# A change to a kernel

A Trainium2 kernel in Tile. Each change is traced through the code before it is run; then its result is given, and at the end why.

## The inputs

From the reference program:

~~~python
D_MODEL = 1024
BATCH = 1
SEQ = 512
DEPTH = 2
RWKV_HEADS = 8
RWKV_HEAD_DIM = 64
RWKV_DIM = RWKV_HEADS * RWKV_HEAD_DIM
DECAY_LORA = 64
ICLR_LORA = 64
GATE_LORA = 128
LNX_EPS = 64e-5
MLA_HEADS = 8
QK_NOPE_DIM = 64
QK_ROPE_DIM = 32
V_HEAD_DIM = 64
Q_LORA_RANK = 256
KV_LORA_RANK = 128
ROPE_THETA = 10000.0
Q_BLOCK = 128
NEG_INF = -1e30
FFN_DIM = 2816
CONV_WIDTH = 3
NORM_EPS = 1e-6
MAX_POS_OFFSET = 1024
SHIFT_COLS = 3 * RWKV_DIM + DECAY_LORA + ICLR_LORA + GATE_LORA
MLA_COLS = Q_LORA_RANK + KV_LORA_RANK + QK_ROPE_DIM
GATE_COLS = 2 * D_MODEL
IN_COLS = SHIFT_COLS + MLA_COLS + GATE_COLS
kernel_name = 'hybrid_rwkv7_mla_convffn'
~~~

The reference program's inputs, by name, type and shape:

~~~text
x: float32 [1, 512, 1024]
positions: int32 [1, 512]
attn_norm: float32 [2, 1024]
w_in: float32 [2, 1024, 4256]
mu_shift: float32 [2, 1792]
decay_base: float32 [2, 512]
w_decay_up: float32 [2, 64, 512]
iclr_base: float32 [2, 512]
w_iclr_up: float32 [2, 64, 512]
w_gate_up: float32 [2, 128, 512]
k_k: float32 [2, 512]
k_a: float32 [2, 512]
r_k: float32 [2, 8, 64]
lnx_w: float32 [2, 512]
lnx_b: float32 [2, 512]
w_out_rwkv: float32 [2, 512, 1024]
q_norm: float32 [2, 256]
w_q_up: float32 [2, 256, 768]
kv_norm: float32 [2, 128]
w_kv_up: float32 [2, 128, 1024]
w_out_mla: float32 [2, 512, 1024]
w_out: float32 [2, 1024, 1024]
ffn_norm: float32 [2, 1024]
w_ffn_up: float32 [2, 1024, 5632]
conv_w: float32 [2, 3, 2816]
conv_b: float32 [2, 2816]
w_ffn_down: float32 [2, 2816, 1024]
final_norm: float32 [1024]
~~~

## The kernel

This version passes the check below. Parts that the changes do not touch are left out, as marked.

~~~python
import math
from contextlib import ExitStack, contextmanager
import numpy as np
import concourse.bass as bass
import concourse.tile as tile
from concourse import mybir
F32 = mybir.dt.float32
F32R = mybir.dt.float32r
I32 = mybir.dt.int32
AF = mybir.ActivationFunctionType
ALU = mybir.AluOpType
PSUM = bass.MemoryType.PSUM
DRAM = bass.MemoryType.DRAM
D = 1024
S = 512
DEPTH = 2
HEADS = 8
FFN = 2816
KT = D // 128
FT = FFN // 128
NORM_EPS = 1e-6
LNX_EPS = 64e-5
ATT_SCALE = 96.0 ** -0.5
CDEC = math.exp(-0.5)
VEC = {}
# ... lines 26 to 31 left out
NVEC = _n
C_ID, C_BLK, C_ONE, C_MASK, C_CAUS = 0, 128, 256, 384, 640
C_COL = 1152
COLS = ["invf1", "frac1", "ph1", "sg1", "invf2", "frac2", "ph2", "sg2"]
C_MH = C_COL + len(COLS)
NCONST = C_MH + 32
# ... lines 38 to 53 left out
    inv = np.power(10000.0, -np.arange(0, 32, 2) / 32.0).astype(np.float32)
# ... lines 55 to 63 left out
def _blocks(w):
    k, m = w.shape
    return w.reshape(k // 128, 128, m // 128, 128).transpose(2, 0, 1, 3).reshape(-1, 128, 128)
_W_IN_RWKV = ([np.r_[1664:1792], np.r_[1536:1664]]
              + [np.r_[b + 128 * p:b + 128 * p + 128] for p in range(4) for b in (512, 0, 1024)])
_W_IN_GATE = [np.r_[2208 + 128 * i:2208 + 128 * i + 128] for i in range(16)]
_pe = np.r_[2176:2208]
_sw = np.r_[2192:2208, 2176:2192]
_W_IN_MLA = [np.r_[1792:1920], np.r_[1920:2048], np.r_[2048:2176], np.concatenate([_pe, _pe, _sw, _sw])]
GATES = (range(2, 4), range(4, 6), range(6, 9), range(9, 12), range(12, 16), range(0, 2))
_W_OUT_ORDER = ([(m, k) for m in range(3) for k in range(6)] + [(m, k) for m in range(3) for k in range(6, 8)]
# ... lines 75 to 78 left out
    def tiles(idx):
        if not idx:
            return np.zeros((0, 128, 128), np.float32)
        return _blocks(np.concatenate([w[:, i] for i in idx], axis=1))
    out.append(tiles(_W_IN_RWKV[:2]).reshape(2, 8, 128, 128).transpose(1, 0, 2, 3).reshape(16, 128, 128))
    out.append(tiles([_W_IN_GATE[i] for i in GATES[5]]))
# ... lines 85 to 90 left out
    out.append(tiles([_W_IN_GATE[i] for i in GATES[4]]))
# ... lines 92 to 107 left out
NUNIT = (14 + 1 + 16 + 4 + 2 + 1 + 4 + 4 + 8 + 2 * FT + FT)
NUNITS = DEPTH * NUNIT
HELD = 3
def prep(inputs):
    a = {k: np.asarray(v) for k, v in inputs.items()}
    ws = np.concatenate([_stream(a, l) for l in range(DEPTH)], 0)
    assert ws.shape[0] == NUNITS * 8
    ws = np.ascontiguousarray(ws.reshape(NUNITS, 8, 128, 128).transpose(0, 2, 1, 3)).reshape(NUNITS, 128, 1024)
    vec = np.zeros((128, DEPTH * NVEC), np.float32)
    for l in range(DEPTH):
        for name, (o, n) in VEC.items():
            src = {"mu": "mu_shift"}.get(name, name)
            v = a[src] if src == "final_norm" else a[src][l]
            v = v.reshape(-1)
            if name == "mu":
                v = v[np.concatenate(_W_IN_RWKV)]
            vec[:, l * NVEC + o:l * NVEC + o + n] = v.reshape(n, 128).T
    x = np.ascontiguousarray(a["x"][0].T).reshape(KT, 128, S)
    pos = np.ascontiguousarray(a["positions"].reshape(1, S))
    return {"in_x": x, "in_pos": pos, "in_w": ws, "in_vec": vec, "in_const": _consts()}
def build(ctx, tc, x, pos, wst, vecd, constd, out):
    nc = tc.nc
    V, A, G, PE = nc.vector, nc.scalar, nc.gpsimd, nc.tensor
    def pool(**kw):
        return tc.tile_pool(reuse_waits="tile", **kw)
    cp = ctx.enter_context(pool(name="const", bufs=1))
    wp = ctx.enter_context(pool(name="wts", bufs=2))
    xp = ctx.enter_context(pool(name="xop", bufs=16))
# ... lines 136 to 138 left out
    def accs(name, bufs):
        with pool(name=name, bufs=bufs, space=PSUM) as p:
            accp.append(p)
            yield
            accp.pop()
    dp = ctx.enter_context(pool(name="dram", bufs=1, space=DRAM))
    vec = cp.tile([128, DEPTH * NVEC], F32, name="vec")
    nc.scalar.dma_start(vec, vecd)
    cst = cp.tile([128, NCONST], F32, name="cst")
    ident = cst[:, C_ID:C_ID + 128]
# ... lines 149 to 151 left out
    mhalf = cst[:, C_MH:C_MH + 32]
    col = {n: cst[:, C_COL + i:C_COL + i + 1] for i, n in enumerate(COLS)}
    def vc(l, name, i=0, n=1):
        o = l * NVEC + VEC[name][0] + i
        return vec[:, o:o + n]
    state = {"next": 0}
    ready = []
    def parts(r, hi, lo):
        A.copy(hi, r)
        V.tensor_tensor(lo, r, hi.bitcast(F32), ALU.subtract)
        return hi, lo
    def produce():
        u = state["next"]
        state["next"] = u + 1
        raw = wp.tile([128, 1024], F32, name="raw", tag="raw", bufs=2)
        nc.sync.dma_start(raw, wst[u])
        if u >= NUNITS - HELD:
            tag = "xa" if u < NUNITS - 1 else "xb"
            ready.append([parts(raw[:, c:c + 512], *[xp.tile([128, 512], F32R, name=n, tag=tag, bufs=8)
                                                     for n in ("whi", "wlo")]) for c in (0, 512)])
        else:
            hi, lo = [wp.tile([128, 1024], F32R, name=n, tag=n, bufs=2) for n in ("whi", "wlo")]
            ready.append([parts(raw, hi, lo)])
    def unit():
        while len(ready) < 2 and state["next"] < NUNITS:
            produce()
        return ready.pop(0)
    class Blocks:
        def __init__(self):
            self.cur, self.i = None, 8
        def get(self):
            if self.i == 8:
                self.cur, self.i = unit(), 0
            n = 8 // len(self.cur)
            hi, lo = self.cur[self.i // n]
            c = self.i % n * 128
            self.i += 1
            return hi[:, c:c + 128], lo[:, c:c + 128]
        def whole(self):
            assert self.i == 8
            return unit()[0]
    W = Blocks()
    def mm3(ps, w, xx, first, last):
        PE.matmul(ps, w[0], xx[0], start=first, stop=False)
        PE.matmul(ps, w[0], xx[1], start=False, stop=False)
        PE.matmul(ps, w[1], xx[0], start=False, stop=last)
    def wtile(ops):
        ps = acc()
        for i, o in enumerate(ops):
            mm3(ps, W.get(), o, i == 0, i == len(ops) - 1)
        return ps
    class Part:
        def __init__(self, ops, end):
            self.ops, self.end, self.i, self.ps = ops, end, 0, None
        def go(self, n=8):
            if self.i == 0:
                self.ps = acc()
            for _ in range(min(n, len(self.ops) - self.i)):
                mm3(self.ps, W.get(), self.ops[self.i], self.i == 0, self.i == len(self.ops) - 1)
                self.i += 1
                if self.i == len(self.ops):
                    self.end(self.ps)
    def acc():
        return accp[-1].tile([128, 512], F32, name="acc", tag="acc")
    def split(pool, src, scale, tag, bufs=None):
        hi = pool.tile([128, 512], F32R, name="hi", tag=tag, bufs=bufs)
        lo = pool.tile([128, 512], F32R, name="lo", tag=tag, bufs=bufs)
        if scale is None:
            A.copy(hi, src)
            V.tensor_tensor(lo, src, hi.bitcast(F32), ALU.subtract)
        else:
            A.activation(hi, src, AF.Copy, scale=scale)
            V.scalar_tensor_tensor(lo, src, scale, hi.bitcast(F32), ALU.mult, ALU.subtract)
        return hi, lo
    def xsplit(src, scale, m):
        return split(xp, src, scale, "xa" if m < 4 else "xb", 8)
    def stat():
        return accp[-1].tile([128, 512], F32, name="stat", tag="stat", bufs=2)
    def rsqrt_tok(ps, n, eps, js=range(4), pool=sm, tag="nsq", bufs=1):
        v = rsqrt_col(ps, n, eps, js)
        w = pool.tile([128, 512], F32, name="nw", tag=tag, bufs=bufs)
        a, b = js[0], js[-1] + 1
        A.copy(w[:, 128 * a:128 * b].rearrange("p (j n) -> p j n", n=128),
               v[:, a:b, None].to_broadcast([128, b - a, 128]))
        return w
    def rsqrt_col(ps, n, eps, js=range(4)):
        v = sm.tile([128, 8], F32, name="nv", tag="nv", bufs=2)
        a, b = js[0], js[-1] + 1
        V.tensor_scalar(v[:, a:b], ps[:, a:b], 1.0 / n, eps, ALU.mult, ALU.add)
        G.tensor_tensor(v[:, 4 + a:4 + b], v[:, a:b], mhalf[:, a:b], ALU.pow)
        return v[:, 4:8]
    def spread(w, mul, out, pst, js=range(4)):
        pb = pst()
        for j in js:
            PE.transpose(pb[:, 128 * j:128 * j + 128], w[:, 128 * j:128 * j + 128], ident)
        if out is None:
            return pb
        if mul is None:
            A.copy(out, pb)
        else:
            V.tensor_tensor(out, pb, mul, ALU.mult)
        return out
    def tok_sums(ps, sq, js=range(4)):
        sq = sq if isinstance(sq, list) else [sq]
        for j in js:
            for i, t in enumerate(sq):
                PE.matmul(ps[:, j:j + 1], t[:, 128 * j:128 * j + 128], ones[:, 0:1], start=i == 0, stop=i == len(sq) - 1)
    class Norm:
        def __init__(self, eng=None):
            self.acc, self.eng = None, eng or G
        def add(self, h, hp=None, cols=slice(0, 512)):
            if self.acc is None:
                self.acc = sm.tile([128, 512], F32, name="nacc", tag="nacc", bufs=1)
                A.activation(self.acc, h, AF.Square)
            else:
                sq = hp.tile([128, 512], F32, name="sq", tag="sq", bufs=4) if hp else \
                    sm.tile([128, 512], F32, name="nsq", tag="nsq", bufs=1)
                A.activation(sq[:, cols], h[:, cols], AF.Square)
                self.eng.tensor_tensor(self.acc[:, cols], self.acc[:, cols], sq[:, cols], ALU.add)
        def sums(self, pst=stat):
            ps = pst()
            tok_sums(ps, self.acc)
            self.w = rsqrt_tok(ps, float(D), NORM_EPS)
        def rstd(self, pst=stat):
            return spread(self.w, None, sm.tile([128, 512], F32, name="rstd", tag="rstd", bufs=1), pst)
    def last_sums(nrm, sq, js):
        ps = stat()
        tok_sums(ps, [nrm.acc, sq], js)
        return rsqrt_tok(ps, float(D), NORM_EPS, js, pool=xp, tag="xb", bufs=8)
# ... lines 281 to 302 left out
    gate_d = dp.tile([16, 128, 512], F32, name="gate_d")
    rgate_d = dp.tile([4, 128, 512], F32, name="rgate_d")
    bl_d = dp.tile([4, 128, 512], F32, name="bl_d")
    rope_d = dp.tile([2, 128, 512], F32, name="rope_d")
    h_d = dp.tile([KT, 128, 512], F32, name="h_d")
    der = []
    def derive():
        for l in range(DEPTH):
            d = cp.tile([128, 40], F32, name=f"der{l}")
            V.tensor_scalar(d[:, 0:4], vc(l, "decay_base", 0, 4), 0.5, None, ALU.mult)
            V.tensor_scalar(d[:, 4:8], vc(l, "iclr_base", 0, 4), 0.5, None, ALU.mult)
            V.tensor_scalar(d[:, 8:12], vc(l, "k_k", 0, 4), -1.0, None, ALU.mult)
            V.tensor_scalar(d[:, 12:16], vc(l, "k_a", 0, 4), 0.5, None, ALU.mult)
            V.tensor_scalar(d[:, 16:20], vc(l, "k_a", 0, 4), -0.5, 1.0, ALU.mult, ALU.add)
            V.tensor_scalar(d[:, 20:34], vc(l, "mu", 0, 14), -1.0, 1.0, ALU.mult, ALU.add)
            der.append(d)
    def load_x(hp):
        hs = []
        ops = []
        for m in range(KT):
            if m % 4 == 0:
                raw, hi, lo = [wp.tile([128, 1024], F32R if n != "raw" else F32, name=n, tag=n, bufs=2)
# ... lines 325 to 329 left out
            h = hp.tile([128, 512], F32, name="h", tag="h", bufs=8)
# ... lines 331 to 340 left out
    def mixer(l, ops, nrm, wks):
        with ExitStack() as mx:
            wk = wks.enter_context(pool(name=f"wk{l}", bufs=1))
            AM = wk.tile([128, 8, 8, 128], F32, name="AM")
            AR = [wk.tile([128, 8, 128], F32, name=f"AR{p}") for p in range(4)]
            BT = [wk.tile([128, 8, 128], F32, name=f"BT{p}") for p in range(4)]
            Z = wk.tile([128, 4, 2, 512], F32, name="Z")
            PC = wk.tile([128, 8, 4], F32, name="PC")
            AMu = AM.rearrange("p h (c e) n -> p (h c) (e n)", e=2)
            with pool(name=f"ta{l}", bufs=2) as ta, pool(name=f"pa{l}", bufs=2, space=PSUM) as pa, \
                    accs(f"accA{l}", 3):
                def T(name):
                    return ta.tile([128, 512], F32, name=name, tag="T", bufs=7)
                def TL(name):
                    return ta.tile([128, 520], F32, name=name, tag="TL", bufs=3)
                def mtile():
                    return pa.tile([128, 512], F32, name="m", tag="m", bufs=5)
                def shifted(idx, name, ps=None):
                    if ps is None:
                        ps = wtile(ops)
                    cur = ta.tile([128, 512], F32, name="cur", tag="cur", bufs=2)
                    V.tensor_tensor(cur, ps, rstd, ALU.mult)
                    o = ta.tile([128, 512], F32, name=name, tag="sh", bufs=6)
                    A.activation(o, cur, AF.Copy, scale=der[l][:, 20 + idx:21 + idx])
                    V.scalar_tensor_tensor(o[:, 1:512], cur[:, 0:511], vc(l, "mu", idx), o[:, 1:512], ALU.mult, ALU.add)
                    return o
                d0 = ta.tile([128, 520], F32, name="d0", bufs=1)
                nc.sync.dma_start(d0, constd[:, C_D1:C_D1 + 520])
                def gate(i, pool=ta):
                    ps = wtile(ops)
                    gg = pool.tile([128, 512], F32, name="gg", tag="gg", bufs=2)
                    V.tensor_tensor(gg, ps, rstd, ALU.mult)
                    gate_out(i, gg)
                def gate_end(i, gg):
                    V.tensor_tensor(gg, gg, rstd, ALU.mult)
                    gate_out(i, gg)
                def gate_out(i, gg):
                    A.activation(gg, gg, AF.Tanh, scale=0.5)
                    nc.sync.dma_start(gate_d[i], gg)
                raws = []
                def raw_end(ps):
                    gg = ta.tile([128, 512], F32, name="gg", tag="gg", bufs=2)
                    A.copy(gg, ps)
                    raws.append(gg)
# ... lines 385 to 405 left out
                for p in range(4):
                    ps = mtile()
                    mm3(ps, [w[:, 512 + 128 * p:640 + 128 * p] for w in lor], gh, True, True)
                    gt = ta.tile([128, 512], F32, name="gt", tag="gg", bufs=2)
# ... lines 410 to 413 left out
                for j in range(2):
                    t = ta.tile([128, 512], F32R, name=f"lw{j}", bufs=1)
                    G.tensor_copy(t, lor[j][:, 0:512].bitcast(F32))
                    lw.append(t)
                def pair(p):
# ... lines 419 to 434 left out
                    L = TL("L")
# ... lines 436 to 439 left out
                    P = z
# ... lines 441 to 455 left out
                    n8 = ta.tile([128, 16], F32, name="n8", bufs=2)
# ... lines 457 to 468 left out
                    BK = ta.tile([128, 8, 128], F32, name="BK", tag="BK", bufs=2)
# ... lines 470 to 476 left out
                    BKb = ta.tile([128, 8, 128], F32, name="BKb", tag="BK", bufs=2)
# ... lines 478 to 533 left out
            def sc(name="sc"):
                return pb.tile([128, 512], F32, name=name, tag="sc", bufs=2)
            def xyt():
                return pb.tile([128, 2, 512], F32, name="xy", tag="xy")
            def rows(c):
                return (64, 0) if c % 2 == 0 else (0, 64)
            order = ExitStack()
            order.enter_context(tc.manual_schedule(engines={PE.engine}))
            with pool(name=f"ti{l}", bufs=2) as ti:
                DX = ti.tile([128, 32, 32], F32, name="DX", tag="dx", bufs=1)
                X = ti.tile([128, 32, 32], F32, name="X", bufs=1)
                T11 = ti.tile([128, 32, 32], F32, name="T11", bufs=1)
# ... lines 546 to 549 left out
                for s in range(1, 31):
                    tm = ti.tile([128, 256], F32, name="tm", tag="tm", bufs=2)
# ... lines 552 to 557 left out
                T22 = ti.tile([128, 32, 32], F32, name="T22", tag="dx", bufs=1)
                V.transpose(T22.rearrange("p u t -> p t u"), X)
                def back(e):
                    for r0, c0, hf in quad:
                        if (r0 < 64) == bool(e):
                            A.copy(AMu[r0:r0 + 32, :, c0:c0 + 32], T22[r0:r0 + 32])
                back(0)
                tabs = []
                for i in range(2):
                    t = ti.tile([128, 512], F32, name="tab", bufs=2)
# ... lines 568 to 570 left out
                def lat_end(ps):
                    i = len(lat)
                    o = (tl if i < 3 else ti).tile([128, 512], F32, name=f"lat{i}", bufs=1)
                    V.tensor_tensor(o, ps, rstd, ALU.mult)
                    lat.append(o)
                    if i < 3:
                        sq.append(ti.tile([128, 512], F32, name="lsq", tag="lsq", bufs=3))
                        A.activation(sq[i], o, AF.Square)
                def a_ak_v(i):
                    ps = xyt()
                    for hd in range(8):
                        for e in range(2):
                            ur, vr = rows(e)
                            PE.matmul(ps[ur:ur + 64, e, 64 * hd:64 * hd + 64], AM[vr:vr + 64, hd, 2 * i + e, ur:ur + 64],
                                      Z[vr:vr + 64, i, e, 64 * hd:64 * hd + 64], start=True, stop=True, tile_position=(vr, ur))
                    for e in range(2):
                        ur, vr = rows(e)
                        A.copy(Z[ur:ur + 64, i, e, :], ps[ur:ur + 64, e, :])
                def lsum(i, t, n):
                    ssq = sc()
                    tok_sums(ssq, t)
                    return rsqrt_tok(ssq, n, NORM_EPS, pool=ti, tag="lsq", bufs=3)
                def gpart(i):
                    def end(ps):
                        gg = tl.tile([128, 512], F32, name="gg", tag="gg", bufs=2)
                        V.tensor_tensor(gg, ps, rstd, ALU.mult)
                        gate_out(i, gg)
                    return Part(ops, end)
# ... lines 599 to 606 left out
                kp = tl.tile([128, 512], F32, name="kp", bufs=1)
                k2 = ti.tile([128, 512], F32, name="k2", tag="lsq", bufs=3)
# ... lines 609 to 611 left out
                rq = tl.tile([128, 512], F32, name="rq", bufs=1)
                spread(w0, tabs[1], rq, sc)
                a_ak_v(1)
                rk = ti.tile([128, 512], F32, name="rk", tag="lsq", bufs=3)
                spread(w1, None, rk, sc)
                V.scalar_tensor_tensor(lat[2], lat[2], vc(l, "kv_norm"), rk, ALU.mult, ALU.mult)
                parts4[4].go(4)
# ... lines 619 to 624 left out
                for b in range(2):
                    ps = sc()
                    for u in range(16 * b, 16 * b + 16):
                        for r0, c0 in half:
                            PE.matmul(ps[r0 + 32:r0 + 64, 32 * (u % 16):32 * (u % 16) + 32],
                                      AMu[r0:r0 + 32, u, c0 + 32:c0 + 64], T11[r0:r0 + 32, u, :],
                                      start=True, stop=True, tile_position=(r0, r0 + 32))
                    Q = ti.tile([128, 16, 32], F32, name="Q", tag="Q", bufs=2)
                    for r0, c0 in half:
# ... lines 634 to 636 left out
                for b in range(2):
                    ps = sc()
                    for u in range(16 * b, 16 * b + 16):
                        for r0, c0 in half:
                            PE.matmul(ps[r0:r0 + 32, 32 * (u % 16):32 * (u % 16) + 32], Qs[b][r0 + 32:r0 + 64, u % 16, :],
                                      T22[r0 + 32:r0 + 64, u, :], start=True, stop=True, tile_position=(r0 + 32, r0))
                    pss.append(ps)
                for r0, c0 in half:
                    for b in range(2):
                        (V.tensor_copy if b else A.copy)(AMu[r0:r0 + 32, 16 * b:16 * b + 16, c0 + 32:c0 + 64],
                                                         pss[b][r0:r0 + 32, :].rearrange("p (u s) -> p u s", s=32))
                back(1)
                parts4[6].go(2)
            with pool(name=f"tb{l}", bufs=2) as tb:
                def MT(name, tag, bufs=3):
                    return tb.tile([128, 512], F32, name=name, tag=tag, bufs=bufs)
                oops = []
                def attention(yops, ow):
                    while parts4[7].i < 8:
                        parts4[6 if parts4[6].i < 8 else 7].go(1)
                        yield
                    qops = [split(xp, lat[i], vc(l, "q_norm", i), "xa", 8) for i in range(2)]
                    kvop = split(xp, lat[2], None, "xa", 8)
                    wkv = W.whole()
                    lk = []
                    for j in range(2):
                        t = tb.tile([128, 512], F32R, name=f"lk{j}", bufs=1)
                        G.tensor_copy(t, wkv[j][:, 0:512].bitcast(F32))
                        lk.append(t)
                    Vt = tb.tile([128, 4, 512], F32, name="Vt", bufs=1)
                    for b in range(4):
                        ps = acc()
                        for j, (a, w) in enumerate(((0, 0), (1, 0), (0, 1))):
                            PE.matmul(ps, kvop[a][:, 128 * b:128 * b + 128], wkv[w][:, 512:1024], start=j == 0, stop=j == 2)
                        A.copy(Vt[:, b, :], ps)
                        yield
                    qs, ks = {}, {}
                    def project(p):
                        psk = acc()
                        mm3(psk, [w[:, 128 * p:128 * p + 128] for w in lk], kvop, True, True)
                        ks[p] = []
                        for hh in range(2):
                            K = MT("K", "qk", 8)
                            A.copy(K[0:64, :], psk[64 * hh:64 * hh + 64, :])
                            G.tensor_copy(K[64:128, :], kp[64:128, :])
                            ks[p].append(K)
                        yield
                        qs[p] = []
                        for hh in range(2):
                            psq = acc()
                            for j in range(2):
                                mm3(psq, W.get(), qops[j], j == 0, j == 1)
                                if j == 0:
                                    yield
                            q = MT("q", "qk", 8)
                            V.tensor_tensor(q, psq, rq, ALU.mult)
                            qs[p].append(q)
                            yield
                    Ps, PTs, po = {}, {}, {}
                    def scores(p, b):
                        n = 128 * (b + 1)
                        sps = [sc(), sc()]
                        for hh in range(2):
                            PE.matmul(sps[hh][:, 0:n], qs[p][hh][:, 128 * b:128 * b + 128], ks[p][hh][:, 0:n],
                                      start=True, stop=True)
                        Ps[p, b] = []
                        for hh in range(2):
                            P = MT("P", "P", 4)
                            mn = tb.tile([128, 4], F32, name="mn", bufs=6)
                            V.tensor_tensor_reduce(out=P[:, 0:n], in0=sps[hh][:, 0:n],
                                                   in1=cst[:, C_CAUS + 512 - n:C_CAUS + 512], scale=-ATT_SCALE,
                                                   scalar=1e30, op0=ALU.add, op1=ALU.min, accum_out=mn[:, 0:1])
                            A.activation(P[:, 0:n], P[:, 0:n], AF.Exp, bias=mn[:, 0:1], scale=-1.0, accum_out=mn[:, 1:2])
                            V.reciprocal(mn[:, 2:3], mn[:, 1:2])
                            A.activation(P[:, 0:n], P[:, 0:n], AF.Copy, scale=mn[:, 2:3])
                            Ps[p, b].append(P)
                    def turned(p, b, hh):
                        n = 128 * (b + 1)
                        pt = pb.tile([128, 512], F32, name="pt", tag="pt")
                        for kb in range(b + 1):
                            PE.transpose(pt[:, 128 * kb:128 * kb + 128], Ps[p, b][hh][:, 128 * kb:128 * kb + 128], ident)
                        PT = MT("PT", "PT", 4)
                        (A.copy if b % 2 else V.tensor_copy)(PT[:, 0:n], pt[:, 0:n])
                        PTs.setdefault((p, b), []).append(PT)
                    def values(p, b):
                        if b == 0:
                            po[p] = pb.tile([128, 512], F32, name="po", tag="po")
                        for kb in range(b + 1):
                            for hh in range(2):
                                hd = 2 * p + hh
                                PE.matmul(po[p][64 * hh:64 * hh + 64, 128 * b:128 * b + 128], Vt[:, kb, 64 * hd:64 * hd + 64],
                                          PTs[p, b][hh][:, 128 * kb:128 * kb + 128], start=kb == 0, stop=kb == b,
                                          tile_position=(0, 64 * hh))
                        if b == 3:
                            oops.append(split(xp, po[p], None, "xb", 8))
                    yield from project(0)
                    steps = [(p, b) for p in range(4) for b in range(4)]
                    for t in range(18):
                        if t < 16:
                            p, b = steps[t]
                            if b == 0:
                                extra = project(p + 1) if p < 3 else ow()
                            scores(p, b)
                            yield
                        for _ in range(2 if b < 3 else 3):
                            if next(extra, 0) is None:
                                yield
                        if 0 < t < 17:
                            turned(*steps[t - 1], 0)
                        if t > 1:
                            values(*steps[t - 2])
                        if 0 < t < 17:
                            yield
                            turned(*steps[t - 1], 1)
                        yield
                yops = []
                def ow():
                    for part in firsts:
                        for _ in range(4):
                            part.go(1)
                            yield
                def ow_end(ps):
                    m = len(gas)
                    ga = AM[:, m, 0:4, :].rearrange("p c n -> p (c n)")
                    nc.sync.dma_start(ga, gate_d[m])
                    V.scalar_tensor_tensor(ga, ga, 1.0, ps, ALU.add, ALU.mult)
                    gas.append(ga)
                gas = []
                firsts = [Part(yops, ow_end) for _ in range(4)]
                att = attention(yops, ow)
                def filler(n):
                    for _ in range(n):
                        next(att, None)
                St = [None]
                for c in range(8):
                    i, e = divmod(c, 2)
                    ur, vr = rows(c)
                    xy = xyt()
                    if c:
                        for p in range(4):
                            for hh in range(2):
                                k0 = 64 * hh
                                PE.matmul(xy[ur:ur + 64, hh, 64 * p:64 * p + 64], AR[p][k0:k0 + 64, c, ur:ur + 64],
                                          St[c][k0:k0 + 64, p, :], start=True, stop=True, tile_position=(k0, ur))
                        xs = tl.tile([128, 4, 2, 64], F32, name="xs", bufs=1)
                        V.tensor_tensor(xs[ur:ur + 64], xy[ur:ur + 64, :, 0:256].rearrange("p h (q i) -> p q h i", i=64),
                                        Z[ur:ur + 64, i, e, :].rearrange("p (q h i) -> p q h i", h=2, i=64), ALU.add)
                        xs = xs.rearrange("p q h i -> p (q h) i")
                        filler(2)
                    else:
                        xs = Z[:, i, e, :].rearrange("p (h i) -> p h i", i=64)
                    for hd in range(8):
                        PE.matmul(xy[ur:ur + 64, hd % 2, 256 + 64 * (hd // 2):320 + 64 * (hd // 2)], AM[ur:ur + 64, hd, c, ur:ur + 64],
                                  xs[ur:ur + 64, hd, :], start=True, stop=True, tile_position=(ur, ur))
                    V.tensor_copy(Z[ur:ur + 64, i, e, :].rearrange("p (q h i) -> p q h i", h=2, i=64),
                                  xy[ur:ur + 64, :, 256:512].rearrange("p h (q i) -> p q h i", i=64))
                    filler(2)
                    if c < 7:
                        for p in range(4):
                            for hh in range(2):
                                hd = 2 * p + hh
                                PE.matmul(xy[64 * hh:64 * hh + 64, 0, 64 * p:64 * p + 64], BT[p][:, c, 64 * hh:64 * hh + 64],
                                          Z[:, i, e, 64 * hd:64 * hd + 64], start=True, stop=True, tile_position=(0, 64 * hh))
                        Sn = tl.tile([128, 4, 64], F32, name="St", tag="St", bufs=7)
                        ps = xy[:, 0, 0:256].rearrange("p (q i) -> p q i", i=64)
                        if c:
                            tmp = tl.tile([128, 4, 64], F32, name="tmp", tag="tmp", bufs=1)
                            G.tensor_tensor(tmp, St[c], PC[:, c, :, None].to_broadcast([128, 4, 64]), ALU.mult)
                            V.tensor_tensor(Sn, ps, tmp, ALU.add)
                        else:
                            V.tensor_copy(Sn, ps)
                        St.append(Sn)
                        filler(1)
                def chunk_out(i):
                    xy = xyt()
                    for p in range(4):
                        for e, hh in ((0, 0), (1, 1), (0, 1), (1, 0)):
                            c = 2 * i + e
                            ur, vr = rows(e)
                            k0 = 64 * hh
                            if c:
                                PE.matmul(xy[vr:vr + 64, hh, 64 * p:64 * p + 64], AR[p][k0:k0 + 64, c, vr:vr + 64],
                                          St[c][k0:k0 + 64, p, :], start=p == 0, stop=False, tile_position=(k0, vr))
                    for hh in range(2):
                        for p in range(4):
                            for e in range(2):
                                c = 2 * i + e
                                ur, vr = rows(e)
                                hd = 2 * p + hh
                                PE.matmul(xy[vr:vr + 64, hh, 64 * p:64 * p + 64], AM[:, hd, c, vr:vr + 64],
                                          Z[:, i, e, 64 * hd:64 * hd + 64], start=c == 0 and p == 0, stop=p == 3,
                                          tile_position=(0, vr))
                    A.copy(Z[:, i, 0, :].rearrange("p (q h i) -> p q h i", h=2, i=64),
                           xy[:, :, 0:256].rearrange("p h (q i) -> p q h i", i=64))
                def group_norm(i):
                    Y = Z[:, i, 0, :].rearrange("p (h i) -> p h i", i=64)
                    s2 = Z[:, i, 1, :].rearrange("p (h i) -> p h i", i=64)
                    mu = tb.tile([128, 24], F32, name="mu", bufs=4)
                    V.tensor_reduce(mu[:, 0:8], Y, mybir.AxisListType.X, ALU.add)
                    V.tensor_scalar(mu[:, 0:8], mu[:, 0:8], 1.0 / 64, None, ALU.mult)
                    V.tensor_tensor(Y, Y, mu[:, 0:8, None].to_broadcast([128, 8, 64]), ALU.subtract)
                    A.activation(s2, Y, AF.Square)
                    V.tensor_reduce(mu[:, 8:16], s2, mybir.AxisListType.X, ALU.add)
                    V.tensor_scalar(mu[:, 8:16], mu[:, 8:16], 1.0 / 64, LNX_EPS, ALU.mult, ALU.add)
                    G.tensor_tensor(mu[:, 16:24], mu[:, 8:16], mhalf[:, 0:8], ALU.pow)
                    return mu[:, 16:24]
                def group_scale(i, gr):
                    Y = Z[:, i, 0, :].rearrange("p (h i) -> p h i", i=64)
                    G.tensor_tensor(Y, Y, gr[:, :, None].to_broadcast([128, 8, 64]), ALU.mult)
                def yop(ps, p):
                    for i in range(4):
                        PE.transpose(ps[:, 128 * i:128 * i + 128], Z[:, i, 0, 128 * p:128 * p + 128], ident)
                    bl = tb.tile([128, 512], F32, name="bl", tag="yl", bufs=2)
                    nc.sync.dma_start(bl, bl_d[p])
                    gt = tb.tile([128, 512], F32, name="rg", tag="yl", bufs=2)
                    nc.sync.dma_start(gt, rgate_d[p])
                    V.scalar_tensor_tensor(bl, ps, vc(l, "lnx_w", p), bl, ALU.mult, ALU.add)
                    V.tensor_tensor(bl, bl, gt, ALU.mult)
                    yops.append(split(xp, bl, None, "xa", 8))
                for i in range(4):
                    chunk_out(i)
                    filler(2)
                grs = []
                for i in range(4):
                    grs.append(group_norm(i))
                for i, gr in enumerate(grs):
                    group_scale(i, gr)
                filler(6)
                for p in range(0, 4, 2):
                    ps = xyt()
                    yop(ps[:, 0, :], p)
                    yop(ps[:, 1, :], p + 1)
                    filler(2)
                for _ in att:
                    pass
# ... lines 872 to 874 left out
                for m in range(4, KT):
                    ow_end(wtile(yops))
        return oops, gas
    for l in range(DEPTH):
        if l == 0:
# ... lines 880 to 883 left out
        wks = ExitStack()
        oops, gas = mixer(l, ops, nrm, wks)
        with pool(name=f"h{l + 1}", bufs=8, side="right") as hp, accs(f"accC{l}", 6):
            with pool(name=f"mg{l}", bufs=16, side="right") as mp:
                mops = []
                gbs = []
                for m in range(KT + 1):
                    if m < KT:
                        pb = wtile(oops)
                        gb = mp.tile([128, 512], F32, name="gb", tag="gl", bufs=4)
                        nc.sync.dma_start(gb, gate_d[8 + m])
                        V.scalar_tensor_tensor(gb, gb, 1.0, pb, ALU.add, ALU.mult)
                        V.tensor_tensor(gb, gb, gas[m], ALU.add)
                        gbs.append(gb)
                    if m:
                        mops.append(split(mp, gbs[m - 1], 0.5, "mop", 16))
                wks.close()
                hs, fops = [], []
                nrm = Norm()
                outs = {}
                for m, k in _W_OUT_ORDER:
# ... lines 905 to 910 left out
                    res = mp.tile([128, 512], F32, name="res", tag="gl", bufs=4)
                    nc.sync.dma_start(res, x[m] if l == 0 else h_d[m])
                    h = hp.tile([128, 512], F32, name="h", tag="h", bufs=8)
                    V.tensor_tensor(h, ps, res, ALU.add)
# ... lines 915 to 917 left out
            with pool(name=f"ff{l}", bufs=44) as fp:
                hops = []
                first = []
                with tc.manual_schedule(engines={PE.engine}):
                    first.append(wtile(fops))
                    for n in range(3):
                        part = Part(fops, first.append)
                        part.go(4 if n == 0 else 8)
                        if n == 0:
                            nrm.sums()
                            part.go(4)
                            rstd = nrm.rstd()
                for i in range(FT):
                    pg = first[2 * i] if i < 2 else wtile(fops)
                    u = fp.tile([128, 528], F32, name="u", tag="ft", bufs=7)
                    V.memset(u[:, 0:2], 0.0)
                    V.tensor_tensor(u[:, 2:514], pg, rstd, ALU.mult)
                    c = fp.tile([128, 528], F32, name="c", tag="ft", bufs=7)
                    cc = c[:, 0:512]
                    A.activation(cc, u[:, 2:514], AF.Identity, bias=vc(l, "conv_b", i), scale=vc(l, "conv_w", 2 * FT + i))
                    V.scalar_tensor_tensor(cc, u[:, 1:513], vc(l, "conv_w", FT + i), cc, ALU.mult, ALU.add)
                    V.scalar_tensor_tensor(cc, u[:, 0:512], vc(l, "conv_w", i), cc, ALU.mult, ALU.add)
                    A.activation(cc, cc, AF.Gelu)
                    G.tensor_tensor(cc, cc, rstd, ALU.mult)
                    pv = first[2 * i + 1] if i < 2 else wtile(fops)
                    V.tensor_tensor(cc, cc, pv, ALU.mult)
                    hops.append(split(fp, cc, None, "hid", 44))
                nrm = Norm(V)
                nops = []
                last = l + 1 == DEPTH
                for m in range(KT - last):
                    ps = wtile(hops)
                    V.tensor_tensor(hs[m], hs[m], ps, ALU.add)
                    nrm.add(hs[m])
                    if last:
                        A.activation(hs[m], hs[m], AF.Copy, scale=vc(l, "final_norm", m))
                    else:
                        nops.append(xsplit(hs[m], vc(l + 1, "attn_norm", m), m))
                        nc.sync.dma_start(h_d[m], hs[m])
                ops = nops
                if last:
                    m = KT - 1
                    ws = [W.get() for _ in range(FT)]
                    with tc.manual_schedule(engines={PE.engine}):
                        for f in range(2):
# ... lines 963 to 965 left out
                            for k in range(FT):
                                mm3(ps[:, c], ws[k], [o[:, c] for o in hops[k]], k == 0, k == FT - 1)
                                if f and k == 3:
                                    rs0 = last_sums(nrm, sq, range(2))
                                if f and k == 12:
                                    rs0 = spread(rs0, None, None, stat, range(2))
                            V.tensor_tensor(hs[m][:, c], hs[m][:, c], ps[:, c], ALU.add)
                            sq = sm.tile([128, 512], F32, name="sq7", tag="nsq", bufs=1)
                            A.activation(sq[:, c], hs[m][:, c], AF.Square)
                            A.activation(hs[m][:, c], hs[m][:, c], AF.Copy, scale=vc(l, "final_norm", m))
                        tk = [[acc(), acc()] for _ in js]
                        def turn(i):
                            for j in range(2):
                                PE.transpose(tk[j][i // 4][:, 128 * (i % 4):128 * (i % 4) + 128],
                                             hs[i][:, 256 + 128 * j:384 + 128 * j], ident)
                        for i in range(6):
                            turn(i)
# ... lines 983 to 990 left out
                    for j in range(2):
                        for i in range(2):
                            o = fp.tile([128, 528], F32, name="o", tag="ft", bufs=7)[:, 0:512]
                            if i:
                                A.activation(o, tk[j][i], AF.Copy, scale=v[:, 2 + j:3 + j])
                            else:
                                V.tensor_scalar(o, tk[j][i], v[:, 2 + j:3 + j], None, ALU.mult)
                            nc.sync.dma_start(out[1][:, 1024 * j + 512 * i:1024 * j + 512 * i + 512], o)
def kernel(**inputs):
    import concourse.bacc as _bacc
    import concourse.tile as _tile
    from concourse.bass_utils import run_bass_kernel_spmd as _run
    arrays = prep(inputs)
    nc = _bacc.Bacc("TRN2", target_bir_lowering=False, num_devices=1, dynamic_dma_scratch_size=1024)
    args = [nc.dram_tensor(n, a.shape, mybir.dt.from_np(a.dtype), kind="ExternalInput").ap() for n, a in arrays.items()]
    args.append(nc.dram_tensor("out_0_dram", (2, 128, 2048), F32, kind="ExternalOutput").ap())
    with _tile.TileContext(nc) as tc:
# ... lines 1008 to 1015 left out
~~~

## The check

Each version is built for the chip and then run in the instruction-level simulator with its race detector on. The run must end, and the outputs must be finite and agree with the reference within bounds. A version can fail by a data race, a semaphore race, a deadlock, NaN or inf, wrong values, a read of memory that it has not written, or a refusal by the build. The simulator fills memory that was never written with NaN and refuses most reads of bytes that still belong to an earlier tile. Tile gives a tile its slot at its first write; tiles of one tag take their slots in the order in which the code first writes them, while other ready work may be reordered; a deadlock over slots is found when the kernel is built.

## Change 1, to the kernel above

~~~diff
--- before.py
+++ after.py
@@ -676,7 +676,7 @@
                         mm3(psk, [w[:, 128 * p:128 * p + 128] for w in lk], kvop, True, True)
                         ks[p] = []
                         for hh in range(2):
-                            K = MT("K", "qk", 8)
+                            K = MT("K", "qk", 7)
                             A.copy(K[0:64, :], psk[64 * hh:64 * hh + 64, :])
                             G.tensor_copy(K[64:128, :], kp[64:128, :])
                             ks[p].append(K)
@@ -688,11 +688,11 @@
                                 mm3(psq, W.get(), qops[j], j == 0, j == 1)
                                 if j == 0:
                                     yield
-                            q = MT("q", "qk", 8)
+                            q = MT("q", "qk", 7)
                             V.tensor_tensor(q, psq, rq, ALU.mult)
                             qs[p].append(q)
                             yield
-                    Ps, PTs, po = {}, {}, {}
+                    Ps, PTs, po, sums = {}, {}, {}, {}
                     def scores(p, b):
                         n = 128 * (b + 1)
                         sps = [sc(), sc()]
@@ -700,15 +700,17 @@
                             PE.matmul(sps[hh][:, 0:n], qs[p][hh][:, 128 * b:128 * b + 128], ks[p][hh][:, 0:n],
                                       start=True, stop=True)
                         Ps[p, b] = []
+                        if b == 0:
+                            sums[p] = tb.tile([128, 16], F32, name="ls", bufs=2)
                         for hh in range(2):
                             P = MT("P", "P", 4)
-                            mn = tb.tile([128, 4], F32, name="mn", bufs=6)
+                            mn = tb.tile([128, 1], F32, name="mn", bufs=6)
+                            j = 2 * b + hh
                             V.tensor_tensor_reduce(out=P[:, 0:n], in0=sps[hh][:, 0:n],
                                                    in1=cst[:, C_CAUS + 512 - n:C_CAUS + 512], scale=-ATT_SCALE,
                                                    scalar=1e30, op0=ALU.add, op1=ALU.min, accum_out=mn[:, 0:1])
-                            A.activation(P[:, 0:n], P[:, 0:n], AF.Exp, bias=mn[:, 0:1], scale=-1.0, accum_out=mn[:, 1:2])
-                            V.reciprocal(mn[:, 2:3], mn[:, 1:2])
-                            A.activation(P[:, 0:n], P[:, 0:n], AF.Copy, scale=mn[:, 2:3])
+                            A.activation(P[:, 0:n], P[:, 0:n], AF.Exp, bias=mn[:, 0:1], scale=-1.0,
+                                         accum_out=sums[p][:, j:j + 1])
                             Ps[p, b].append(P)
                     def turned(p, b, hh):
                         n = 128 * (b + 1)
@@ -728,7 +730,20 @@
                                           PTs[p, b][hh][:, 128 * kb:128 * kb + 128], start=kb == 0, stop=kb == b,
                                           tile_position=(0, 64 * hh))
                         if b == 3:
-                            oops.append(split(xp, po[p], None, "xb", 8))
+                            o = MT("o", "R", 2)
+                            A.copy(o, po[p])
+                            V.tensor_tensor(o, o, inv[p], ALU.mult)
+                            oops.append(split(xp, o, None, "xb", 8))
+                    inv = {}
+                    def inverse(p):
+                        V.reciprocal(sums[p][:, 8:16], sums[p][:, 0:8])
+                        r = MT("r", "R", 2)
+                        G.tensor_copy(r.rearrange("p (j i) -> p j i", i=64), sums[p][:, 8:16, None].to_broadcast([128, 8, 64]))
+                        return r
+                    def inverse_rows(p, r):
+                        inv[p] = pb.tile([128, 512], F32, name="pt", tag="pt")
+                        for b in range(4):
+                            PE.transpose(inv[p][:, 128 * b:128 * b + 128], r[:, 128 * b:128 * b + 128], ident)
                     yield from project(0)
                     steps = [(p, b) for p in range(4) for b in range(4)]
                     for t in range(18):
@@ -743,11 +758,18 @@
                                 yield
                         if 0 < t < 17:
                             turned(*steps[t - 1], 0)
-                        if t > 1:
+                        if t > 1 and t % 4 != 1:
                             values(*steps[t - 2])
+                        elif t > 4:
+                            late = steps[t - 2]
                         if 0 < t < 17:
                             yield
                             turned(*steps[t - 1], 1)
+                        if t and t % 4 == 0:
+                            r = inverse(t // 4 - 1)
+                        if t > 1 and t % 4 == 1:
+                            inverse_rows(t // 4 - 1, r)
+                            values(*late)
                         yield
                 yops = []
                 def ow():
@@ -767,6 +789,45 @@
                 def filler(n):
                     for _ in range(n):
                         next(att, None)
+                def chunk_out(i):
+                    ps = [sc("co"), sc("co")]
+                    begun = set()
+                    def put(e, hh, p, w, x, pos, last):
+                        ur, vr = rows(e)
+                        PE.matmul(ps[hh][vr:vr + 64, 64 * p:64 * p + 64], w, x, start=(e, hh) not in begun, stop=last,
+                                  tile_position=(pos, vr))
+                        begun.add((e, hh))
+                    for p in range(4):
+                        for e, hh in ((0, 0), (1, 1), (0, 1), (1, 0)):
+                            c, k0 = 2 * i + e, 64 * hh
+                            vr = rows(e)[1]
+                            if c:
+                                put(e, hh, p, AR[p][k0:k0 + 64, c, vr:vr + 64], St[c][k0:k0 + 64, p, :], k0, False)
+                    for hh in range(2):
+                        for p in range(4):
+                            for e in range(2):
+                                vr = rows(e)[1]
+                                hd = 2 * p + hh
+                                put(e, hh, p, AM[:, hd, 2 * i + e, vr:vr + 64], Z[:, i, e, 64 * hd:64 * hd + 64], 0,
+                                    p == 3)
+                    for hh in range(2):
+                        A.copy(Z[:, i, 0, :].rearrange("p (q h i) -> p q h i", h=2, i=64)[:, :, hh, :],
+                               ps[hh][:, 0:256].rearrange("p (q i) -> p q i", i=64))
+                def group_norm(i):
+                    Y = Z[:, i, 0, :].rearrange("p (h i) -> p h i", i=64)
+                    s2 = Z[:, i, 1, :].rearrange("p (h i) -> p h i", i=64)
+                    mu = tb.tile([128, 24], F32, name="mu", bufs=4)
+                    V.tensor_reduce(mu[:, 0:8], Y, mybir.AxisListType.X, ALU.add)
+                    V.tensor_scalar(mu[:, 0:8], mu[:, 0:8], 1.0 / 64, None, ALU.mult)
+                    V.tensor_tensor(Y, Y, mu[:, 0:8, None].to_broadcast([128, 8, 64]), ALU.subtract)
+                    A.activation(s2, Y, AF.Square)
+                    V.tensor_reduce(mu[:, 8:16], s2, mybir.AxisListType.X, ALU.add)
+                    V.tensor_scalar(mu[:, 8:16], mu[:, 8:16], 1.0 / 64, LNX_EPS, ALU.mult, ALU.add)
+                    G.tensor_tensor(mu[:, 16:24], mu[:, 8:16], mhalf[:, 0:8], ALU.pow)
+                    return mu[:, 16:24]
+                def group_scale(i, gr):
+                    Y = Z[:, i, 0, :].rearrange("p (h i) -> p h i", i=64)
+                    G.tensor_tensor(Y, Y, gr[:, :, None].to_broadcast([128, 8, 64]), ALU.mult)
                 St = [None]
                 for c in range(8):
                     i, e = divmod(c, 2)
@@ -782,7 +843,12 @@
                         V.tensor_tensor(xs[ur:ur + 64], xy[ur:ur + 64, :, 0:256].rearrange("p h (q i) -> p q h i", i=64),
                                         Z[ur:ur + 64, i, e, :].rearrange("p (q h i) -> p q h i", h=2, i=64), ALU.add)
                         xs = xs.rearrange("p q h i -> p (q h) i")
-                        filler(2)
+                        if c in (2, 4, 6):
+                            chunk_out(c // 2 - 1)
+                            gr = group_norm(c // 2 - 1)
+                            group_scale(c // 2 - 1, gr)
+                        else:
+                            filler(2)
                     else:
                         xs = Z[:, i, e, :].rearrange("p (h i) -> p h i", i=64)
                     for hd in range(8):
@@ -807,42 +873,6 @@
                             V.tensor_copy(Sn, ps)
                         St.append(Sn)
                         filler(1)
-                def chunk_out(i):
-                    xy = xyt()
-                    for p in range(4):
-                        for e, hh in ((0, 0), (1, 1), (0, 1), (1, 0)):
-                            c = 2 * i + e
-                            ur, vr = rows(e)
-                            k0 = 64 * hh
-                            if c:
-                                PE.matmul(xy[vr:vr + 64, hh, 64 * p:64 * p + 64], AR[p][k0:k0 + 64, c, vr:vr + 64],
-                                          St[c][k0:k0 + 64, p, :], start=p == 0, stop=False, tile_position=(k0, vr))
-                    for hh in range(2):
-                        for p in range(4):
-                            for e in range(2):
-                                c = 2 * i + e
-                                ur, vr = rows(e)
-                                hd = 2 * p + hh
-                                PE.matmul(xy[vr:vr + 64, hh, 64 * p:64 * p + 64], AM[:, hd, c, vr:vr + 64],
-                                          Z[:, i, e, 64 * hd:64 * hd + 64], start=c == 0 and p == 0, stop=p == 3,
-                                          tile_position=(0, vr))
-                    A.copy(Z[:, i, 0, :].rearrange("p (q h i) -> p q h i", h=2, i=64),
-                           xy[:, :, 0:256].rearrange("p h (q i) -> p q h i", i=64))
-                def group_norm(i):
-                    Y = Z[:, i, 0, :].rearrange("p (h i) -> p h i", i=64)
-                    s2 = Z[:, i, 1, :].rearrange("p (h i) -> p h i", i=64)
-                    mu = tb.tile([128, 24], F32, name="mu", bufs=4)
-                    V.tensor_reduce(mu[:, 0:8], Y, mybir.AxisListType.X, ALU.add)
-                    V.tensor_scalar(mu[:, 0:8], mu[:, 0:8], 1.0 / 64, None, ALU.mult)
-                    V.tensor_tensor(Y, Y, mu[:, 0:8, None].to_broadcast([128, 8, 64]), ALU.subtract)
-                    A.activation(s2, Y, AF.Square)
-                    V.tensor_reduce(mu[:, 8:16], s2, mybir.AxisListType.X, ALU.add)
-                    V.tensor_scalar(mu[:, 8:16], mu[:, 8:16], 1.0 / 64, LNX_EPS, ALU.mult, ALU.add)
-                    G.tensor_tensor(mu[:, 16:24], mu[:, 8:16], mhalf[:, 0:8], ALU.pow)
-                    return mu[:, 16:24]
-                def group_scale(i, gr):
-                    Y = Z[:, i, 0, :].rearrange("p (h i) -> p h i", i=64)
-                    G.tensor_tensor(Y, Y, gr[:, :, None].to_broadcast([128, 8, 64]), ALU.mult)
                 def yop(ps, p):
                     for i in range(4):
                         PE.transpose(ps[:, 128 * i:128 * i + 128], Z[:, i, 0, 128 * p:128 * p + 128], ident)
@@ -853,15 +883,9 @@
                     V.scalar_tensor_tensor(bl, ps, vc(l, "lnx_w", p), bl, ALU.mult, ALU.add)
                     V.tensor_tensor(bl, bl, gt, ALU.mult)
                     yops.append(split(xp, bl, None, "xa", 8))
-                for i in range(4):
-                    chunk_out(i)
-                    filler(2)
-                grs = []
-                for i in range(4):
-                    grs.append(group_norm(i))
-                for i, gr in enumerate(grs):
-                    group_scale(i, gr)
-                filler(6)
+                chunk_out(3)
+                group_scale(3, group_norm(3))
+                filler(10)
                 for p in range(0, 4, 2):
                     ps = xyt()
                     yop(ps[:, 0, :], p)
@@ -1001,7 +1025,7 @@
     import concourse.tile as _tile
     from concourse.bass_utils import run_bass_kernel_spmd as _run
     arrays = prep(inputs)
-    nc = _bacc.Bacc("TRN2", target_bir_lowering=False, num_devices=1, dynamic_dma_scratch_size=1024)
+    nc = _bacc.Bacc("TRN2", target_bir_lowering=False, num_devices=1, dynamic_dma_scratch_size=512)
     args = [nc.dram_tensor(n, a.shape, mybir.dt.from_np(a.dtype), kind="ExternalInput").ap() for n, a in arrays.items()]
     args.append(nc.dram_tensor("out_0_dram", (2, 128, 2048), F32, kind="ExternalOutput").ap())
     with _tile.TileContext(nc) as tc:
~~~

### Trace

1. Hunks in order.
- `K` and `q`: tag "qk" goes from 8 to 7 slots.
- `scores`: new tile `ls` [128,16] (bufs 2) at b == 0; `mn` shrinks to [128,1]; the Exp sum goes to column `2*b+hh` of `ls`; per-tile normalisation is removed.
- `values` at b == 3: new `o` (tag "R", 2 slots), multiplied by PSUM `inv[p]`.
- New `inverse` (`r`, tag "R") and `inverse_rows` (PSUM tag "pt").
- Step loop: `values` of b == 3 is deferred behind `inverse_rows`.
- `chunk_out` moves to two "sc" tiles; `chunk_out`, `group_norm`, `group_scale` are called at c = 2, 4, 6.
- Tail: `chunk_out(3)`, `filler(10)`.
- DMA scratch 1024 to 512.

2. Tag "qk" with 7 slots. `project(0)` writes K0, K1, q0, q1 (4 slots). In the t loop `extra = project(p + 1)` is advanced 2, 2, 2, 3 times over b = 0..3. `project` yields five times: after the K pair, after j == 0 and after q for each hh.
- t = 0: call 1 writes K0', K1' (tiles 5, 6); call 2 issues mm3 for j = 0.
- t = 1: call 3 writes q0' (tile 7); call 4 issues mm3 j = 0 into the second `psq`.
- t = 2: call 5 issues mm3 j = 1 and writes q1' (tile 8) with `V.tensor_tensor(q, psq, rq, ALU.mult)`. Call 6 returns the default 0.

Does tile 8 find a slot? K0, K1, q0, q1 are all read again by `scores(0, 3)` at t = 3, through `qs[p][hh][:, 128 * b:...]` and `ks[p][hh][:, 0:n]`. Tiles 5 to 7 live until t = 7. Eight tiles are live at t = 2 in code order, which matches the old count of 8. So the q1' write must be held until a matmul of `scores(0, 3)` has finished.

3. Is the held write a cycle? It is, if the t = 3 score matmuls depend on anything behind the q1' write. `tc.manual_schedule(engines={PE.engine})` names only PE; Vector work may be reordered. PE work ahead of `scores(0, 3)` in code order, after the q1' write:
- `turned(0,1,0)`, `values(0,0)`, `turned(0,1,1)`: these use "pt", "PT", "po", "P". Their copies (`A.copy` for b odd, `V.tensor_copy` for b even) carry no "qk" tag and do not read q1'.
- RWKV chunk matmuls and the Vector ops between them, wherever they fall: none has the tag "qk".
- The `sc()` slots for `scores(0, 3)` are freed by reads that are traced before the q1' write.
- `psq` holds one "acc" slot while q1' is held. Between t = 2 and t = 3 no `acc()` is requested: the generator is exhausted, and `project(2)` first asks at t = 4, after `scores(1, 0)`.

The next "qk" write after q1' is K0'' at t = 4, so the tag order adds no edge. With the Vector queue free to place the q1' write later, `scores(0,3)` hh = 0 completes, K0 and q0 are released, and q1' is written before `scores(1, 0)` needs it. No cycle follows from these lines. For p = 1, 2 the pattern repeats at t = 6, 10. At p = 3 `extra` is `ow()` with no "qk" tile. A residual risk remains, since the wait now crosses engines.

4. Filler count against `yops`. Old calls before the first `yop`: c = 0 gives 3, c = 1..6 give 5 each, c = 7 gives 4, total 37; then 8 + 6 = 51. New: three `filler(2)` vanish, 31, plus 10 = 41, plus 2 between the `yop` pairs = 43. Fewer calls means attention is traced later relative to `yop`, so `ow()` (first run at t = 12) still finds `yops` full, and the kvop/qops "xa" reads come later.

5. Tag "xa", 8 slots. `qops` takes 4, `kvop` 2; earlier `ops` hold 8 until the gate parts end. `yops` needs 8 more. `qops` is last read in `project(3)`, at t = 10. Where is attention at call 41? The first while loop's yield count depends on left-out lines (599 to 636); call it g. Then 4 Vt yields and 5 for `project(0)`. Yields per t: t = 0 has 1 + 2 + 1 = 4; t = 1 has 5; t = 2 has 1 + 1 + 2 = 4; t = 3 has 3; the next two groups give 5, 5, 4, 3. The last `qops` read (call 5 at t = 10) comes after 16 + 17 + 5 + 5 + 1 = 44 yields, plus 9 + g: call 54 + g. `kvop` is last read at t = 8's first call, after 33 + 1 yields: call 44 + g.

In the old code the `yop`s sit after calls 51 and 53, also before 54 + g. So `yops` splits already waited for "xa" slots in the passing version; the question is what changed. All `yop` PE transposes need only `xyt()`; `ps` is freed by the `bl` ops. Tag "yl" has 2 slots: `bl`, `gt` of p = 0. `bl` is released only after its `split`, which needs two "xa" slots: 8 − 6 = 2 are free, so yop 0 completes. Yop 1 gets "yl", consumes `ps[:, 1, :]`, and its split is held for kvop's slots.

6. Second pair, after call 43. `ps = xyt()` is available, since yop 1 has read its half. Yop 2: `bl` takes the slot freed by yop 1's `gt`; its `gt` needs yop 1's `bl`, held on "xa". `ps` stays live, but attention's later PE work uses "acc", "sc", "pt", "po", not "xy". `project(3)` proceeds, frees kvop then qops, and the splits drain. The same shape of wait existed before; no PE instruction ahead of `project(3)` depends on it.

7. `inverse` timing. t = 4: `sums[0]` columns 0..7 were written at t = 0..3; `sums[1]` takes the second slot. t = 5: `late = steps[3]`; `turned(0,3,1)` was done at t = 4. `inv[0]` takes "pt" after the PT copy of `turned(1,0,1)` and is read in `values(0,3)`. At t = 17, `elif t > 4` sets `steps[15]`, `r` comes from t = 16. "R": `r` and `o`, 2 slots. `po[0]` is released by `A.copy(o, po[p])` before `values(1,0)` at t = 6.

8. Layout. `r[token, 64*(2b+hh)+i]`; block b is columns 128b..128b+128, transposed to row 64·hh+i, column token. This matches `po[64*hh.., 128*b..]`. One PSUM input in `V.tensor_tensor(o, o, inv[p])`; GpSimd touches only SBUF.

9. `chunk_out`. Each hh has its own bank; `start` falls on the first write per (e, hh), in disjoint quadrants. For c = 0 the first write is the AM matmul at p = 0; later p find cleared bits and overwrite. The Trainium skill, "PSUM — Partial Sum Buffer", allows this for disjoint columns. A bank sees row position 64·hh, then full 128-row matmuls, as before. At c = 2, `Z[:, 0]` and `St[1]` are final, and the loop does not read `Z[:, 0]` again. Two "sc" slots: earlier score tiles are released by reduces already traced.

10. Space: "qk" −2 KiB, "R" +4 KiB, "ls" +128 B, scratch −512 B; the total cannot be formed. No printed DMA uses GpSimd.

11. Weighing. Values, first writes and PSUM flags close. The riskiest point is the q1' write at t = 2 with seven slots; it closes through the release by `scores(0, 3)`, which depends on nothing behind it, provided Vector work is reordered around it. A slot deadlock ranks first among possible faults, lack of SBUF space second. The forecast is a pass.

Verdict before the run: it passes the check (chance of passing: 58 in 100).

### Result

The version passed the check. It also gave the right result on a Trainium2 chip.

## Why change 1 passed

A near version failed with a data race:

~~~text
PsumBankConflict: PSUM bank conflict (core 0): PE WRITE(co_2358) and the earlier PE WRITE(co_2358) both use PSUM bank 3, partitions 64-95, and nothing orders them: the earlier instruction is PE instruction #1257 and engine PE is only synchronized with PE instructions through #1245. PSUM collision: two Tensor Engine matmuls from different row tiles (stationary operands at SBUF partitions 64 and 0, tiling mode 64x64) write the same PSUM bank quadrant (partitions 64-127 and 64-127) without ordering. The PE array runs different row tiles of one tiling mode concurrently; on trn2 this is NRT error 1004 (PSUM_COLLISION) at 4 or more fp32 columns per matmul and silently wrong sums at 1-2 columns.
[cut]
~~~

From that version to this one:

~~~diff
--- before.py
+++ after.py
@@ -791,11 +791,11 @@
                         next(att, None)
                 def chunk_out(i):
-                    ps = sc("co").rearrange("p (h n) -> p h n", h=2)
+                    ps = [sc("co"), sc("co")]
                     begun = set()
                     def put(e, hh, p, w, x, pos, last):
                         ur, vr = rows(e)
-                        PE.matmul(ps[vr:vr + 64, hh, 64 * p:64 * p + 64], w, x, start=e not in begun, stop=last,
+                        PE.matmul(ps[hh][vr:vr + 64, 64 * p:64 * p + 64], w, x, start=(e, hh) not in begun, stop=last,
                                   tile_position=(pos, vr))
-                        begun.add(e)
+                        begun.add((e, hh))
                     for p in range(4):
                         for e, hh in ((0, 0), (1, 1), (0, 1), (1, 0)):
@@ -810,7 +810,8 @@
                                 hd = 2 * p + hh
                                 put(e, hh, p, AM[:, hd, 2 * i + e, vr:vr + 64], Z[:, i, e, 64 * hd:64 * hd + 64], 0,
-                                    hh == 1 and p == 3)
-                    A.copy(Z[:, i, 0, :].rearrange("p (q h i) -> p q h i", h=2, i=64),
-                           ps.rearrange("p h (q i) -> p q h i", i=64))
+                                    p == 3)
+                    for hh in range(2):
+                        A.copy(Z[:, i, 0, :].rearrange("p (q h i) -> p q h i", h=2, i=64)[:, :, hh, :],
+                               ps[hh][:, 0:256].rearrange("p (q i) -> p q i", i=64))
                 def group_norm(i):
                     Y = Z[:, i, 0, :].rearrange("p (h i) -> p h i", i=64)
~~~

The fragile place is the first loop of `chunk_out`. `put` issues 64×64 matmuls at `tile_position=(pos, vr)` with `pos = k0 = 64 * hh`. The pairs (1, 1) and (1, 0) both have e = 1, so vr = 64: both write partitions 64 to 127, one from row tile 64 and one from row tile 0.

The rule is in the Trainium skill, "PSUM — Partial Sum Buffer": different row tiles of one tiling mode must not write one bank × quadrant unsynchronised, even at disjoint columns. The message agrees.

The near version took one `sc("co")` tile, 512 fp32 and so one bank, and split it by `h=2` into 256-column halves. Both row tiles then hit that bank. The message names `co_2358`, bank 3, partitions 64-95 and stationary operands at 64 and 0, and its tiling mode 64x64 rules out the `AM` matmuls, whose stationary operands span all 128 partitions, so the pair is two `AR[p]` matmuls with e = 1, one of each hh. Each writes 64 columns, past the message's threshold of 4 for error 1004; on a chip, not run.

`ps = [sc("co"), sc("co")]` with `ps[hh]` gives each hh its own bank, so each bank sees one 64-row position. `start=(e, hh) not in begun` clears the bits once per bank and partition half. The original kernel was protected by `xyt()`, shape [128, 2, 512], one bank per hh. This version also ran correctly on the chip.

The trace in hindsight. The forecast was right. Step 9 decided it: "Each hh has its own bank" and "A bank sees row position 64·hh". It never stated the row-tile rule, closed on "as before", and step 11 ranked the "qk" slots higher. The counts 51, 41, 43, 44 + g and 54 + g recount correctly. Step 3 guessed that Vector work is reordered. Steps 5 and 6 rested on g from left-out lines; steps 6 and 7 rested on unprinted slot counts for "xy" and "pt". The pass settles the slot-deadlock and SBUF-space doubts: this version has neither fault.

To carry over. When a change moves row-tiled matmuls to another PSUM tile, list for each bank × quadrant the `tile_position` rows that write it. Different row tiles of one tiling mode need separate banks, separate quadrants or an explicit order; disjoint columns are not enough.
